# A change to a kernel

A Trainium2 kernel in raw Bass. Each change is traced through the code before it is run; then its result is given, and at the end why.

## The inputs

From the reference program:

~~~python
D_MODEL = 1024
BATCH = 1
SEQ = 1024
DEPTH = 1
DEC_BATCH = 1
DEC_SEQ = 32
PAST_LEN = 2048
CHUNK = 64
D_MIX = D_MODEL
D_MLSTM = D_MIX // 2
N_MLSTM_HEADS = 4
DH = D_MLSTM // N_MLSTM_HEADS
D_POOL = D_MIX - D_MLSTM
POOL_WINDOWS = (2, 4, 8, 16)
N_POOL_GROUPS = len(POOL_WINDOWS)
D_POOL_GROUP = D_POOL // N_POOL_GROUPS
POOL_STATE = max(POOL_WINDOWS) - 1
D_IN = 4 * D_MLSTM + 2 * N_MLSTM_HEADS + D_POOL
N_EXPERT_GROUPS = 4
EXPERTS_PER_GROUP = 4
N_EXPERTS = N_EXPERT_GROUPS * EXPERTS_PER_GROUP
TOP_K_INNER = 2
D_EXPERT = 512
EPS = 1e-6
M_INIT = -1e30
kernel_name = "hymba_mlstm_multipool_hiermoe_stream_step"
_drawn_inputs = setup_inputs
def setup_inputs(seed: int = 0) -> dict:
    key = jax.random.key(seed)
    ks = jax.random.split(key, 24)
    f32 = jnp.float32
    H = N_MLSTM_HEADS
    def nrm(k, shape, scale):
        return jax.random.normal(k, shape, f32) * scale
    b_gates = jnp.concatenate([nrm(ks[8], (DEPTH, H), 0.1),
                               jnp.linspace(3.0, 6.0, H, dtype=f32)[None, :] + nrm(ks[9], (DEPTH, H), 0.1)], axis=-1)
    return {
        'x_prompt': nrm(ks[0], (BATCH, SEQ, D_MODEL), 1.0),
        'x_sample': nrm(ks[1], (DEC_BATCH, DEC_SEQ, D_MODEL), 1.0),
        'state_mlstm_C': nrm(ks[2], (DEPTH, DEC_BATCH, H, DH, DH), 0.05),
        'state_mlstm_n': nrm(ks[3], (DEPTH, DEC_BATCH, H, DH), 0.05),
        'state_mlstm_m': nrm(ks[4], (DEPTH, DEC_BATCH, H), 1.0),
        'cache_pool': nrm(ks[5], (DEPTH, DEC_BATCH, POOL_STATE, D_POOL), 1.0),
        'norm1_g': 1.0 + nrm(ks[6], (DEPTH, D_MODEL), 0.02),
        'w_in': nrm(ks[7], (DEPTH, D_MODEL, D_IN), D_MODEL ** -0.5),
        'b_gates': b_gates,
        'mh_norm_g': 1.0 + nrm(ks[10], (DEPTH, D_MLSTM), 0.02),
        'pool_w': nrm(ks[11], (DEPTH, N_POOL_GROUPS, D_POOL_GROUP, D_POOL_GROUP), D_POOL_GROUP ** -0.5),
        'pool_scale': 1.0 + nrm(ks[12], (DEPTH, D_POOL), 0.1),
        'w_out': nrm(ks[13], (DEPTH, D_MIX, D_MODEL), D_MIX ** -0.5),
        'norm2_g': 1.0 + nrm(ks[14], (DEPTH, D_MODEL), 0.02),
        'w_router_group': nrm(ks[15], (DEPTH, D_MODEL, N_EXPERT_GROUPS), D_MODEL ** -0.5),
        'b_router_group': nrm(ks[16], (DEPTH, N_EXPERT_GROUPS), 0.01),
        'w_router_expert': nrm(ks[17], (DEPTH, D_MODEL, N_EXPERTS), D_MODEL ** -0.5),
        'b_router_expert': nrm(ks[18], (DEPTH, N_EXPERTS), 0.01),
        'w_gate': nrm(ks[19], (DEPTH, N_EXPERTS, D_MODEL, D_EXPERT), D_MODEL ** -0.5),
        'w_up': nrm(ks[20], (DEPTH, N_EXPERTS, D_MODEL, D_EXPERT), D_MODEL ** -0.5),
        'w_down': nrm(ks[21], (DEPTH, N_EXPERTS, D_EXPERT, D_MODEL), D_EXPERT ** -0.5),
        'norm_f_g': 1.0 + nrm(ks[22], (D_MODEL,), 0.02),
    }
def setup_inputs(seed=0):
    import zlib
    import numpy as np
    out = dict(_drawn_inputs(seed))
    spreads = {}
    factors = {'mh_norm_g': 3.517,
     'b_router_group': 5.02,
     'b_router_expert': 25.015,
     'norm_f_g': 8.017,
     'norm2_g': 3.296}
    for name, (base, spread) in spreads.items():
        noise = np.random.default_rng([zlib.crc32(name.encode()), seed]).standard_normal(out[name].shape)
        drawn = base * np.exp(spread * noise) if base else spread * noise
        out[name] = jnp.asarray(drawn.astype(out[name].dtype))
    for name, factor in factors.items():
        out[name] = (out[name] * factor).astype(out[name].dtype)
    return out
~~~

## The kernel

This version passes the check below. Parts that the changes do not touch are left out, as marked.

~~~python
import concourse.bass as bass
from concourse import mybir
from contextlib import ExitStack
def hymba_step(nc, x_prompt, x_sample, state_C, state_n, state_m, cache_pool, norm1_g, w_in, b_gates,
               mh_norm_g, pool_w, pool_scale, w_out, norm2_g, w_rg, b_rg, w_re, b_re,
               w_gate, w_up, w_down, norm_f_g,
               y_prompt, y_sample, C_prompt, n_prompt, m_prompt, pool_prompt,
               C_sample, n_sample, m_sample, pool_sample):
    F32, I32, U32 = mybir.dt.float32, mybir.dt.int32, mybir.dt.uint32
    ALU, ACT, AX = mybir.AluOpType, mybir.ActivationFunctionType, mybir.AxisListType
    P = 128
    D = x_prompt.shape[2]
    SEQ, DEC = x_prompt.shape[1], x_sample.shape[1]
    H, DH = state_C.shape[2], state_C.shape[3]
    DM = H * DH
    NG, GW = pool_w.shape[1], pool_w.shape[2]
    HIST = cache_pool.shape[2]
    DIN = w_in.shape[2]
    NE, FE = w_gate.shape[1], w_gate.shape[3]
    EG = w_rg.shape[2]
    EPG = NE // EG
    EPS = 1e-6
    M_INIT = -1e30
    KD = D // P
    KF = FE // P
    NT = SEQ // P + 1
    LAST = NT - 1
    ROWS = [P] * (NT - 1) + [DEC]
    TOK = SEQ + DEC
    V1 = DH + 1
    Q0, K0, V0, O0, G0, U0 = 0, DM, 2 * DM, 3 * DM, 4 * DM, 4 * DM + 2 * H
    HALF = 75
    BLOCK = 2 * HALF
    MAXB = -(-TOK // BLOCK)
    CAP = MAXB * BLOCK
    NB = NE + (2 * TOK - NE) // BLOCK
    TABLE = -(-(NE * CAP + BLOCK) // P) * P
    NR = EG + NE
    XB = ((0, 0, 3), (1, 3, 6), (4, 6, 8))
    YB = (0, 2, 1, 3)
    YQ = (0, 2, 1, 3)
    ids_d = nc.dram_tensor("ids_d", [TABLE, 1], I32).ap()
    h2_d = nc.dram_tensor("h2_d", [TOK, D], F32).ap()
    x1_d = nc.dram_tensor("x1_d", [TOK, D], F32).ap()
    YROWS = -(-NB * BLOCK // P) * P
    ye_d = nc.dram_tensor("ye_d", [YROWS, D], F32).ap()
    ctx = ExitStack()
    with ctx:
        def sb(name, shape, dt=F32):
            return ctx.enter_context(nc.sbuf_tensor(name, shape, dt))
        def sem(name):
            return ctx.enter_context(nc.semaphore(name))
        win = sb("win", [P, KD * DIN])
        win_v = win[:, :].rearrange("p (k n) -> p k n", k=KD)
# ... lines 55 to 63 left out
        qT = sb("qT", [P, 2, H, P])
        kT = sb("kT", [P, 2, H, P])
        vaug = sb("vaug", [P, 2, H, V1])
        sig = sb("sig", [P, 2, DM])
        ubuf = sb("ubuf", [P, 2, NG, HIST + P])
# ... lines 69 to 114 left out
        HM = sb("HM", [P, P])
# ... lines 116 to 142 left out
        RING = 4
# ... lines 144 to 150 left out
        B = [ctx.enter_context(nc.psum_tensor(f"bank{i}", [P, 512], F32)) for i in range(8)]
        def bank(i, rows, a, b):
            return B[i][0:rows, 0:a * b].rearrange("p (a b) -> p a b", a=a)
        x_in = [sem(f"x_in{i}") for i in range(4)]
        names = ["win_v", "win_o", "win_q", "win_k", "win_gu", "wout_in", "g1_in", "ident_ready", "yslot_ready", "small_in", "ids_zeroed", "ye_zeroed",
                 "consts", "pool_step", "act_step", "dve_step",
                 "rs0", "xn_ready", "xT_done", "hT_ready", "v_done", "v_ready", "o_done", "eo_ready",
                 "sig_ready", "q_done", "q_ready", "k_done", "k_ready", "g_done", "gz_ready",
                 "gexp", "gu1", "gln", "gl_ready", "gT_done", "gT_read", "scan_ready", "hexp",
                 "hmT_done", "hmt_ready", "dec4_ready", "dec_done", "dcy_ready", "abc_done", "d_ready", "st_done",
                 "p_ready", "pt_ready", "kt_done", "kw_ready", "num_done", "upd_done", "nsb_ready",
                 "state_ready", "hv_ready", "hs0", "hm_ready", "hmt2_done", "mixa_ready", "u_done",
                 "u_ready", "dlt_ready", "pm_done", "mixb_ready", "out0_done", "out_done", "x1_ready", "rs20",
                 "xn2_ready", "x1_stored", "h2_stored", "h2T_done", "h2T_ready", "lo_done",
                 "lo_read", "rexp_in", "rexp", "route_ready", "rank_done", "rank_read", "slot_ready",
                 "scat0", "scat1", "hist_done", "hist_ready", "ul_ready", "ulT_done", "ul_out",
                 "stores", "table_ready"]
        S = {n: sem(n) for n in names}
# ... lines 169 to 173 left out
        gx_done, gx_ready = sem("gx_done"), sem("gx_ready")
        gu_done = [sem("gu0_done"), sem("gu1_done")]
        silu_ready, hid_ready, d0_used = sem("silu_ready"), sem("hid_ready"), sem("d0_used")
        dn_done, yT_ready, yb_done = sem("dn_done"), sem("yT_ready"), sem("yb_done")
        y_act, y_dve = sem("y_act"), sem("y_dve")
        mixed, fs0, yo_ready, back = sem("mixed"), sem("fs0"), sem("yo_ready"), sem("back")
        def after(eng, name, count):
            eng.wait_ge(S[name], count)
        block = ctx.enter_context(nc.Block())
        SMALL = 13
        @block.sync
        def _(sp):
            def load_x(t):
                src = x_prompt[0, t * P:(t + 1) * P, :] if t < LAST else x_sample[0, :, :]
                sp.dma_start(xbuf[0:ROWS[t], t % 4, :], src).then_inc(x_in[t % 4], 16)
            load_x(0)
            w_src = w_in[0, :, :].rearrange("(k p) n -> p k n", p=P)
            for c, name in ((V0, "win_v"), (O0, "win_o"), (Q0, "win_q"), (K0, "win_k")):
                sp.dma_start(win_v[:, :, c:c + DM], w_src[:, :, c:c + DM]).then_inc(S[name], 16)
                if c == O0:
                    load_x(1)
            sp.dma_start(win_v[:, :, G0:DIN], w_src[:, :, G0:DIN]).then_inc(S["win_gu"], 16)
# ... lines 196 to 201 left out
            FH, DHALF = FE // 2, D // 2
            def load_gate_up(e, half):
                for n, (dst, src) in enumerate(((wg, w_gate), (wu, w_up))):
                    sp.dma_start(dst[:, :, half * FH:(half + 1) * FH],
                                 src[0, bass.ds(e, 1), :, half * FH:(half + 1) * FH].rearrange(
                                     "a (k p) f -> p (a k) f", p=P)).then_inc(w_loaded[2 * half + n], 16)
            def load_down(e, half):
                sp.dma_start(wd[:, :, half * DHALF:(half + 1) * DHALF],
                             w_down[0, bass.ds(e, 1), :, half * DHALF:(half + 1) * DHALF].rearrange(
                                 "a (k p) d -> p (a k) d", p=P)).then_inc(w_loaded[4 + half], 16)
            FILL = 4
            for t in range(NT):
                R = ROWS[t]
# ... lines 215 to 233 left out
            for st, Co, no in ((Cp, C_prompt, n_prompt), (Cs, C_sample, n_sample)):
                sp.dma_start(Co[0, 0].rearrange("h d v -> d h v"), st[:, :, 0:DH]).then_inc(S["stores"], 16)
                sp.dma_start(no[0, 0:1].rearrange("a h d -> d h a"), st[:, :, DH:V1],
                             allow_slow_non_contiguous=True).then_inc(S["stores"], 16)
# ... lines 238 to 260 left out
            def store_y(t):
                R = ROWS[t]
                sp.wait_ge(yo_ready, t + 1)
                dst = y_prompt[0, t * P:t * P + R, :] if t < LAST else y_sample[0, :, :]
                sp.dma_start(dst, yo[t % 2][0:R, :]).then_inc(y_out[t % 2], 16)
# ... lines 266 to 271 left out
        def _(pool):
            step = [0]
            def link(ins):
                step[0] += 1
                ins.then_inc(S["pool_step"], 1)
                pool.wait_ge(S["pool_step"], step[0])
# ... lines 278 to 299 left out
            def carry_wait():
                g.tensor_tensor(pad[:, 1:2], pad[:, 0:1], pad[:, 0:1], ALU.mult).then_inc(carried, 1)
            def pool_mean(t):
                R = ROWS[t]
# ... lines 304 to 310 left out
                if t >= LAST - 1:
                    g.tensor_copy(ulast[:, t - LAST + 1], cur[:, :, R:R + HIST]).then_inc(S["ul_ready"], 1)
                link(g.tensor_tensor(sA[:, :, 0:R + 14], cur[:, :, 0:R + 14], cur[:, :, 1:R + 15], ALU.add))
                link(g.tensor_tensor(sB[:, 1:, 0:R + 12], sA[:, 1:, 0:R + 12], sA[:, 1:, 2:R + 14], ALU.add))
# ... lines 315 to 326 left out
            def causal(t):
                R = ROWS[t]
                after(pool, "p_ready", t + 1)
                g.affine_select(out=dexp[0:R, :, 0:R], in_=dexp[0:R, :, 0:R], compare_op=ALU.is_ge, fill=0.0,
                                base=0, pattern=[[0, H], [1, R]], channel_multiplier=-1).then_inc(S["pt_ready"], 1)
            def scatter(t):
                R = ROWS[t]
                after(pool, "slot_ready", t + 1)
                for n, name in enumerate(("scat0", "scat1")):
                    g.indirect_dma_start(out=ids_d, out_offset=bass.IndirectOffsetOnAxis(
                        ap=slots[0:R, n, t:t + 1].bitcast(U32), axis=0),
                        in_=tokid[0:R, t:t + 1], in_offset=None).then_inc(S[name], 16)
                    after(pool, name, 16 * (t + 1))
# ... lines 340 to 348 left out
            def gather_tokens():
                for n in range(2):
                    g.indirect_dma_start(out=xg[:, n, :], out_offset=None, in_=h2_d,
                                         in_offset=bass.IndirectOffsetOnAxis(ap=idt[:, n:n + 1].bitcast(U32), axis=0)
                                         ).then_inc(gathered[n], 16)
            def load_ids(row):
                pool.dma_start(idt, ids_d[bass.ds(row, BLOCK), :].rearrange("(p c) a -> p (c a)", p=HALF)
                               ).then_inc(ids_in, 16)
# ... lines 357 to 379 left out
            for t in range(NT):
                R = ROWS[t]
                if t >= RING:
                    pool.wait_ge(mixed, 2 * (t - RING + 1))
                for n, dst in enumerate((ya, yb)):
                    g.indirect_dma_start(out=dst[t % RING][0:R, :], out_offset=None, in_=ye_d,
                                         in_offset=bass.IndirectOffsetOnAxis(
# ... lines 387 to 389 left out
        def _(act):
            step = [0]
            def link(ins):
                step[0] += 1
                ins.then_inc(S["act_step"], 1)
                act.wait_ge(S["act_step"], step[0])
            a = nc.scalar
            def rsqrt_start(src, rows, c, n, scale, done):
                link(a.activation(sm[0:rows, c:c + n], src, ACT.Ln, bias=epst[0:rows, :], scale=scale))
                a.activation(sm[0:rows, c + n:c + 2 * n], sm[0:rows, c:c + n], ACT.Exp, scale=-0.5).then_inc(S[done], 1)
            def norm_in(t):
                R = ROWS[t]
                act.wait_ge(x_in[t % 4], 16 * (t // 4 + 1))
                after(act, "xn_ready", t)
                after(act, "xT_done", t)
                link(a.activation(xn[0:R, :], xbuf[0:R, t % 4, :], ACT.Square, accum_out=sm[0:R, 0:1]))
                rsqrt_start(sm[0:R, 0:1], R, 1, 1, 1.0 / D, "rs0")
            def v_o(t):
                R, b = ROWS[t], t % 2
                after(act, "v_done", t + 1)
                a.activation(vaug[0:R, b, :, 0:DH], bank(2, R, H, DH), ACT.Copy).then_inc(S["v_ready"], 1)
                after(act, "o_done", t + 1)
                if t >= 2:
                    after(act, "hm_ready", t - 1)
                a.activation(sig[0:R, b, :], B[3][0:R, :], ACT.Exp, scale=-1.0).then_inc(S["eo_ready"], 1)
            def decay_matrix(t):
                R = ROWS[t]
                after(act, "abc_done", t + 1)
                after(act, "hmt_ready", t + 1)
                after(act, "num_done", t)
                for h in range(H):
                    last = a.activation(dexp[0:R, h, 0:R], bank(4, R, H, R)[:, h], ACT.Exp, bias=hmt[0:R, h:h + 1])
                last.then_inc(S["d_ready"], 1)
            def route_exps(t):
                R = ROWS[t]
                after(act, "rexp_in", t + 1)
                a.activation(rt[0:R, 24:28], rt[0:R, 20:24], ACT.Exp, accum_out=rt[0:R, 28:29])
                a.activation(rt[0:R, 30:31], rt[0:R, 29:30], ACT.Exp).then_inc(S["rexp"], 1)
            def q_k(t):
                R, b = ROWS[t], t % 2
                after(act, "q_done", t + 1)
                a.activation(qT[:, b, :, 0:R], bank(2, P, H, R), ACT.Copy).then_inc(S["q_ready"], 1)
                after(act, "k_done", t + 1)
                a.activation(kT[:, b, :, 0:R], bank(3, P, H, R), ACT.Copy, scale=DH ** -0.5).then_inc(S["k_ready"], 1)
            def gates_u(t):
                R, b = ROWS[t], t % 2
                after(act, "gz_ready", t + 1)
                a.activation(sm[0:R, 60:64], sm[0:R, 56:60], ACT.Exp, scale=-1.0).then_inc(S["gexp"], 1)
                after(act, "gu1", t + 1)
                a.activation(sm[0:R, 68:72], sm[0:R, 64:68], ACT.Ln).then_inc(S["gln"], 1)
                after(act, "u_done", t + 1)
                after(act, "dlt_ready", t)
                a.activation(ubuf[:, b, :, HIST:HIST + R], bank(2, P, NG, R), ACT.Copy).then_inc(S["u_ready"], 1)
            def head_norm(t):
                R = ROWS[t]
                after(act, "hv_ready", t + 1)
                for h in range(H):
                    link(a.activation(nsb[0:R, h, 0:DH], isb[0:R, h, 0:DH], ACT.Square, accum_out=sm[0:R, 16 + h:17 + h]))
                rsqrt_start(sm[0:R, 16:20], R, 20, H, 1.0 / DH, "hs0")
            def head_exps(t):
                R = ROWS[t]
                mprev = m0p[:, :] if t == 0 else m0s[:, :] if t == LAST else mrun[:, (t - 1) % 2, P - 1:P]
                after(act, "scan_ready", t + 1)
                a.activation(HM[32:32 + H, 0:R], A4[:, 0:R], ACT.Exp, bias=mprev)
                a.activation(HM[64:64 + H, 0:R], mrun[:, t % 2, 0:R], ACT.Exp, scale=-1.0)
                a.activation(HM[96:96 + H, 0:R], HM[0:H, 0:R], ACT.Exp, bias=A4[:, R - 1:R])
                a.activation(dec1[:, :], A4[:, R - 1:R], ACT.Exp, bias=mprev).then_inc(S["hexp"], 1)
            def mix_a(t):
                R = ROWS[t]
                after(act, "hmt2_done", t + 1)
                a.activation(mixT[:, 0:H, 0:R], bank(4, P, H, R), ACT.Copy).then_inc(S["mixa_ready"], 1)
            def norm_2(t):
                R = ROWS[t]
                after(act, "x1_ready", 2 * t + 2)
                after(act, "xn2_ready", t)
                after(act, "h2_stored", 16 * t)
                after(act, "h2T_done", t)
                link(a.activation(xn2[0:R, :], xbuf[0:R, t % 4, :], ACT.Square, accum_out=sm[0:R, 8:9]))
                rsqrt_start(sm[0:R, 8:9], R, 9, 1, 1.0 / D, "rs20")
            def small(dst, src):
                act.dma_start(dst, src, allow_slow_non_contiguous=True).then_inc(S["small_in"], 16)
# ... lines 471 to 512 left out
            with act.Fori(1, nblocks + 1) as j:
                for f in range(KF):
                    act.wait_ge(gu_done[f // 2], 2 * j + (f % 2 + 1))
                    act.wait_ge(hid_ready, 4 * j + max(f - 1, 0))
                    a.activation(sgl[:, f % 2, :], B[2 + f % 2][:, 0:BLOCK], ACT.Silu).then_inc(silu_ready, 1)
                for n, (m0, m1) in enumerate(((0, 3), (3, 6), (6, 8))):
                    act.wait_ge(dn_done, 3 * j + (n + 1))
                    a.activation(yT[:, m0:m1, :], bank(5 + n, P, m1 - m0, BLOCK), ACT.Copy).then_inc(yT_ready, 1)
                act.wait_ge(y_stored, 16 * j)
                for q in (1, 3):
                    act.wait_ge(yb_done, 4 * j + (YQ.index(q) + 1))
                    a.activation(yrow[:, q // 2, 512:1024], B[YB[q]][0:HALF, :], ACT.Copy).then_inc(y_act, 1)
                act.wait_ge(y_act, 2 * j + 2)
                act.wait_ge(y_dve, 2 * j + 2)
# ... lines 527 to 530 left out
            for t in range(NT):
                R = ROWS[t]
# ... lines 533 to 537 left out
                link(a.activation(sm[0:R, c + 1:c + 2], sm[0:R, c:c + 1], ACT.Ln, bias=epst[0:R, :], scale=1.0 / D))
                a.activation(sm[0:R, c + 2:c + 3], sm[0:R, c + 1:c + 2], ACT.Exp, scale=-0.5).then_inc(fs0, 1)
        @block.vector
        def _(dve):
            step = [0]
            def link(ins):
                step[0] += 1
                ins.then_inc(S["dve_step"], 1)
                dve.wait_ge(S["dve_step"], step[0])
            v = nc.vector
            def wide(x, shape):
                return x.unsqueeze(2).broadcast_to(shape)
            def newton(rows, ss, y0, c, n, scale):
                t1, t2 = sm[0:rows, c:c + n], sm[0:rows, c + n:c + 2 * n]
                link(v.tensor_scalar(t1, ss, scale, EPS, ALU.mult, ALU.add))
                link(v.tensor_tensor(t2, y0, y0, ALU.mult))
                link(v.tensor_tensor(t2, t2, t1, ALU.mult))
                link(v.tensor_scalar(t2, t2, -0.5, 1.5, ALU.mult, ALU.add))
                link(v.tensor_tensor(t1, t2, y0, ALU.mult))
                return t1
            def norm_x(t):
                R = ROWS[t]
                after(dve, "rs0", t + 1)
                r = newton(R, sm[0:R, 0:1], sm[0:R, 2:3], 3, 1, 1.0 / D)
                after(dve, "xT_done", t)
                v.tensor_scalar(xn[0:R, :], xbuf[0:R, t % 4, :], r, None, ALU.mult).then_inc(S["xn_ready"], 1)
            def h_evac(t):
                R = ROWS[t]
                after(dve, "xT_done", t + 1)
                after(dve, "u_done", t)
                for n in range(2):
                    last = v.tensor_tensor(hT[:, 4 * n:4 * n + 4, 0:R], bank(n, P, 4, R),
                                           wide(g1[:, 4 * n:4 * n + 4], [P, 4, R]), ALU.mult)
                last.then_inc(S["hT_ready"], 1)
            def h2_evac(t):
                R = ROWS[t]
                after(dve, "h2T_done", t + 1)
                after(dve, "lo_done", t)
                for n in range(2):
                    last = v.tensor_tensor(h2T[:, 4 * n:4 * n + 4, 0:R], bank(n, P, 4, R),
                                           wide(g2[:, 4 * n:4 * n + 4], [P, 4, R]), ALU.mult)
                last.then_inc(S["h2T_ready"], 1)
            def sigmoid_o(t):
                R, b = ROWS[t], t % 2
                after(dve, "eo_ready", t + 1)
                link(v.tensor_scalar(sig[0:R, b, :], sig[0:R, b, :], 1.0, None, ALU.add))
                link(v.reciprocal(sig[0:R, b, :], sig[0:R, b, :]))
                link(v.tensor_tensor(sig[0:R, b, :], sig[0:R, b, :], mhg[0:R, :], ALU.mult))
            def mix_start(t):
                R = ROWS[t]
                after(dve, "hmT_done", t + 1)
                after(dve, "d_ready", t)
                v.tensor_copy(hmt[0:R, :], B[7][0:R, 0:P]).then_inc(S["hmt_ready"], 1)
                after(dve, "dec_done", t + 1)
                v.tensor_copy(dcy[:, :], B[0][:, 0:H]).then_inc(S["dcy_ready"], 1)
                after(dve, "kt_done", t + 1)
                dve.wait_ge(S["hmt_ready"], t + 1)
                v.tensor_tensor(kw[0:R, :, :], bank(6, R, H, DH), wide(hmt[0:R, 96:96 + H], [R, H, DH]),
                                ALU.mult).then_inc(S["kw_ready"], 1)
                after(dve, "st_done", t + 1)
                after(dve, "d_ready", t + 1)
                v.tensor_tensor(dexp[0:R, :, 0:R], bank(5, R, H, R), dexp[0:R, :, 0:R], ALU.mult).then_inc(S["p_ready"], 1)
            def logits(t):
                R = ROWS[t]
                after(dve, "lo_done", t + 1)
                v.tensor_tensor(rt[0:R, 0:NR], B[7][0:R, 0:NR], brt[0:R, :], ALU.add).then_inc(S["lo_read"], 1)
                dve.wait_ge(S["lo_read"], t + 1)
            def first_max(R, src, mx, onehot, tmp):
                link(v.tensor_reduce(out=mx, in_=src, axis=AX.X, op=ALU.max))
                link(v.tensor_tensor(tmp, src, mx.broadcast_to([R, 4]), ALU.is_equal))
                link(v.scalar_tensor_tensor(out=tmp, in0=tmp, scalar=-8.0, in1=iof[0:R, 0:4], op0=ALU.mult, op1=ALU.add))
                link(v.tensor_reduce(out=rt[0:R, 159:160], in_=tmp, axis=AX.X, op=ALU.min))
                link(v.tensor_tensor(onehot, tmp, rt[0:R, 159:160].broadcast_to([R, 4]), ALU.is_equal))
            def routing(t):
                R = ROWS[t]
                r = rt[0:R]
                lg, lgs = rt[0:R, 0:EG], rt[0:R, 20:24]
                goh, oh1, oh2, tmp = rt[0:R, 32:36], rt[0:R, 36:40], rt[0:R, 40:44], rt[0:R, 44:48]
                les, les2 = rt[0:R, 48:52], rt[0:R, 52:56]
                mg, m1, m2 = rt[0:R, 56:57], rt[0:R, 57:58], rt[0:R, 58:59]
                cube = rt[0:R, 64:64 + NE]
                first_max(R, lg, mg, goh, tmp)
                link(v.tensor_tensor(lgs, lg, mg.broadcast_to([R, EG]), ALU.subtract))
                link(v.tensor_tensor(cube.rearrange("p (e g) -> p e g", e=EPG),
                                     rt[0:R, EG:NR].rearrange("p (g e) -> p e g", e=EPG),
                                     goh.unsqueeze(1).broadcast_to([R, EPG, EG]), ALU.mult))
                link(v.tensor_reduce(out=les, in_=cube.rearrange("p (e g) -> p e g", e=EPG), axis=AX.X, op=ALU.add))
                first_max(R, les, m1, oh1, tmp)
                link(v.scalar_tensor_tensor(out=les2, in0=oh1, scalar=M_INIT, in1=les, op0=ALU.mult, op1=ALU.add))
                first_max(R, les2, m2, oh2, tmp)
                v.tensor_tensor(rt[0:R, 29:30], m2, m1, ALU.subtract).then_inc(S["rexp_in"], 1)
                for n, o in enumerate((oh1, oh2)):
                    link(v.tensor_tensor(oh[0:R, t, n, :].rearrange("p (g e) -> p g e", e=EPG),
                                         wide(goh, [R, EG, EPG]), o.unsqueeze(1).broadcast_to([R, EG, EPG]), ALU.mult))
                v.tensor_tensor(oh[0:R, t, 2, :], oh[0:R, t, 0, :], oh[0:R, t, 1, :], ALU.add).then_inc(S["route_ready"], 1)
                after(dve, "rexp", t + 1)
                link(v.scalar_tensor_tensor(out=rt[0:R, 60:61], in0=rt[0:R, 30:31], scalar=1.0, in1=rt[0:R, 28:29],
                                            op0=ALU.add, op1=ALU.mult))
                link(v.reciprocal(gates[0:R, 0, t:t + 1], rt[0:R, 60:61]))
                link(v.tensor_tensor(gates[0:R, 1, t:t + 1], gates[0:R, 0, t:t + 1], rt[0:R, 30:31], ALU.mult))
            def places(t):
                R = ROWS[t]
                after(dve, "rank_done", t + 1)
                place = rt[0:R, 80:96]
                link(v.tensor_tensor(place, B[7][0:R, 0:NE], cnt[0:R, :], ALU.add))
                link(v.tensor_tensor(place, place, ecap[0:R, :], ALU.add))
                v.tensor_tensor(cnt[:, :], B[7][:, NE:2 * NE], cnt[:, :], ALU.add).then_inc(S["rank_read"], 1)
                for n in range(2):
                    link(v.tensor_tensor(rt[0:R, 96 + 16 * n:112 + 16 * n], oh[0:R, t, n, :], place, ALU.mult))
                    link(v.tensor_reduce(out=slotf[0:R, n, t:t + 1], in_=rt[0:R, 96 + 16 * n:112 + 16 * n], axis=AX.X, op=ALU.add))
                v.tensor_copy(slots[0:R, :, t:t + 1], slotf[0:R, :, t:t + 1]).then_inc(S["slot_ready"], 1)
            def numerators(t):
                R = ROWS[t]
                after(dve, "upd_done", t + 1)
                after(dve, "hmt2_done", t)
                inter = hmt[0:R, 32:32 + H]
                h3 = B[6][0:R, 0:3 * V1].rearrange("p (a b) -> p a b", a=3)
                link(v.tensor_tensor(isb[0:R, 0:3, :], bank(4, R, 3, V1), wide(inter[:, 0:3], [R, 3, V1]), ALU.mult))
                link(v.tensor_tensor(isb[0:R, 3:4, :], h3[:, 0:1], wide(inter[:, 3:4], [R, 1, V1]), ALU.mult))
                v.tensor_tensor(nsb[0:R, 0:3, :], bank(5, R, 3, V1), isb[0:R, 0:3, :], ALU.add)
                v.tensor_tensor(nsb[0:R, 3:4, :], h3[:, 1:2], isb[0:R, 3:4, :], ALU.add).then_inc(S["nsb_ready"], 1)
                st = Cs if t == LAST else Cp
                for h in range(H):
                    src = B[6][:, 2 * V1:3 * V1] if h == 3 else bank(1, P, 3, V1)[:, h]
                    last = v.scalar_tensor_tensor(out=st[:, h, :], in0=st[:, h, :], scalar=dcy[:, h:h + 1], in1=src,
                                                  op0=ALU.mult, op1=ALU.add)
                last.then_inc(S["state_ready"], 1)
            def gate_logs(t):
                R = ROWS[t]
                gz, az, e, u, lnu = (sm[0:R, c:c + n] for c, n in ((48, 8), (56, 4), (60, 4), (64, 4), (68, 4)))
                nd, ru = sm[0:R, 72:76], sm[0:R, 76:80]
                z = gz[:, H:2 * H]
                after(dve, "g_done", t + 1)
                link(v.tensor_tensor(gz, B[7][0:R, 0:2 * H], bgt[0:R, :], ALU.add))
                v.scalar_tensor_tensor(out=az, in0=z, scalar=-1.0, in1=z, op0=ALU.mult, op1=ALU.max).then_inc(S["gz_ready"], 1)
                after(dve, "gT_done", t)
                link(v.tensor_copy(glg[0:R, 0:H], gz[:, 0:H]))
                after(dve, "gexp", t + 1)
                v.tensor_scalar(u, e, 1.0, None, ALU.add).then_inc(S["gu1"], 1)
                dve.wait_ge(S["gu1"], t + 1)
                link(v.scalar_tensor_tensor(out=nd, in0=u, scalar=1.0, in1=e, op0=ALU.subtract, op1=ALU.subtract))
                link(v.reciprocal(ru, u))
                link(v.tensor_tensor(nd, nd, ru, ALU.mult))
                after(dve, "gln", t + 1)
                link(v.tensor_tensor(nd, lnu, nd, ALU.subtract))
                v.scalar_tensor_tensor(out=glg[0:R, H:2 * H], in0=z, scalar=0.0, in1=nd, op0=ALU.min,
                                       op1=ALU.subtract).then_inc(S["gl_ready"], 1)
            def head_out(t):
                R, b = ROWS[t], t % 2
                den = sm[0:R, 88:92]
                dve.wait_ge(S["nsb_ready"], t + 1)
                raw = nsb[0:R, :, DH:V1]
                link(v.scalar_tensor_tensor(out=den.unsqueeze(2), in0=raw, scalar=-1.0, in1=raw, op0=ALU.mult, op1=ALU.max))
                link(v.tensor_tensor(den, den, hmt[0:R, 64:64 + H], ALU.max))
                link(v.reciprocal(den, den))
                v.tensor_tensor(isb[0:R, :, 0:DH], nsb[0:R, :, 0:DH], wide(den, [R, H, DH]), ALU.mult).then_inc(S["hv_ready"], 1)
                after(dve, "hs0", t + 1)
                r = newton(R, sm[0:R, 16:20], sm[0:R, 24:28], 28, H, 1.0 / DH)
                link(v.tensor_tensor(isb[0:R, :, 0:DH], isb[0:R, :, 0:DH], wide(r, [R, H, DH]), ALU.mult))
                v.tensor_tensor(isb[0:R, :, 0:DH], isb[0:R, :, 0:DH], sig[0:R, b, :].rearrange("p (h d) -> p h d", h=H),
                                ALU.mult).then_inc(S["hm_ready"], 1)
            def scans(t):
                R, b = ROWS[t], t % 2
                mprev = m0p[:, :] if t == 0 else m0s[:, :] if t == LAST else mrun[:, (t - 1) % 2, P - 1:P]
                after(dve, "gT_done", t + 1)
                v.tensor_copy(gt[:, :, 0:R], B[7][0:H, 0:2 * P].rearrange("p (a b) -> p a b", a=2)[:, :, 0:R]
                              ).then_inc(S["gT_read"], 1)
                dve.wait_ge(S["gT_read"], t + 1)
                gi, lf = gt[:, 0, 0:R], gt[:, 1, 0:R]
                link(v.tensor_tensor_scan(bcs[:, 0:R], ones[0:H, 0:R], lf, 0.0, ALU.mult, ALU.add))
                link(v.tensor_tensor_scan(mrun[:, b, 0:R], lf, gi, mprev, ALU.add, ALU.max))
                after(dve, "abc_done", t)
                link(v.tensor_tensor(A4[:, 0:R], bcs[:, 0:R], mrun[:, b, 0:R], ALU.subtract))
                if t >= LAST - 1:
                    link(v.tensor_copy(mfin[:, t - LAST + 1:t - LAST + 2], mrun[:, b, R - 1:R]))
                after(dve, "hmT_done", t)
                v.tensor_tensor(HM[0:H, 0:R], gi, bcs[:, 0:R], ALU.subtract).then_inc(S["scan_ready"], 1)
                after(dve, "hexp", t + 1)
                after(dve, "dec_done", t)
                v.tensor_scalar(dec4[:, :], ident[0:H, 0:H], dec1[:, :], None, ALU.mult).then_inc(S["dec4_ready"], 1)
            def mix_b(t):
                R = ROWS[t]
                after(dve, "pm_done", t + 1)
                after(dve, "out_done", t)
                v.tensor_tensor(mixT[:, H:H + NG, 0:R], bank(0, P, NG, R), wide(psc[:, :], [P, NG, R]),
                                ALU.mult).then_inc(S["mixb_ready"], 1)
            def residual(t):
                R = ROWS[t]
                for n, (name, b) in enumerate((("out0_done", 3), ("out_done", 2))):
                    after(dve, name, t + 1)
                    v.tensor_tensor(xbuf[0:R, t % 4, 512 * n:512 * n + 512], B[b][0:R, :],
                                    xbuf[0:R, t % 4, 512 * n:512 * n + 512], ALU.add).then_inc(S["x1_ready"], 1)
                after(dve, "rs20", t + 1)
                r = newton(R, sm[0:R, 8:9], sm[0:R, 10:11], 11, 1, 1.0 / D)
                after(dve, "h2_stored", 16 * t)
                after(dve, "h2T_done", t)
                v.tensor_scalar(xn2[0:R, :], xbuf[0:R, t % 4, :], r, None, ALU.mult).then_inc(S["xn2_ready"], 1)
# ... lines 735 to 739 left out
            after(dve, "g1_in", 16)
            h_evac(0)
            after(dve, "consts", 1)
            link(v.tensor_copy(iof[:, :], ioi[:, :]))
            link(v.tensor_scalar(ecap[:, :], iof[:, 0:NE], float(CAP), None, ALU.mult))
            for n in range(NG):
                link(v.tensor_scalar(inv0[:, n, :], iof[:, 1:17], float(2 << n), None, ALU.min))
            link(v.reciprocal(inv0[:, :, :], inv0[:, :, :]))
            after(dve, "small_in", 16 * SMALL)
            for i in range(NT + 2):
                if i + 1 < NT:
                    norm_x(i + 1)
                if 2 <= i:
                    h2_evac(i - 2)
                if 2 <= i:
                    logits(i - 2)
                if 1 <= i <= NT:
                    mix_start(i - 1)
                if i < NT:
                    sigmoid_o(i)
                if 2 <= i:
                    routing(i - 2)
                    places(i - 2)
                if 1 <= i <= NT:
                    mix_b(i - 1)
                    numerators(i - 1)
                if i == 0:
                    after(dve, "hist_done", 1)
                    v.tensor_copy(hist_s[:, :, :], bank(5, P, NG, HIST)).then_inc(S["hist_ready"], 1)
                if i < NT:
                    gate_logs(i)
                if 1 <= i <= NT:
                    head_out(i - 1)
                if i < NT:
                    scans(i)
                if i + 1 < NT:
                    h_evac(i + 1)
                if 1 <= i <= NT:
                    residual(i - 1)
            after(dve, "ulT_done", 1)
            for n in range(2):
                last = v.tensor_copy(uout[:, n, :], B[4 + n][0:HIST, :])
            last.then_inc(S["ul_out"], 1)
            NJ = NB + 1
# ... lines 784 to 788 left out
            link(v.tensor_reduce(out=nb, in_=big, axis=AX.X, op=ALU.add))
            link(v.tensor_scalar(nb[:, 0:1], nb[:, 0:1], 1.0, None, ALU.max))
            link(v.tensor_tensor_scan(ci, ones[:, 0:NE], nb, 0.0, ALU.mult, ALU.add))
            link(v.tensor_tensor(bs, ci, nb, ALU.subtract))
# ... lines 793 to 797 left out
            link(v.tensor_reduce(out=ej, in_=tab[:, :, :], axis=AX.X, op=ALU.add))
            link(v.tensor_scalar(ej, ej, float(NE - 1), None, ALU.min))
            link(v.tensor_tensor(tab[:, :, :], iof[0:1, 0:NE].unsqueeze(1).broadcast_to([1, NJ, NE]), wide(ej, [1, NJ, NE]), ALU.is_equal))
            link(v.tensor_tensor(tab[:, :, :], tab[:, :, :], bs.unsqueeze(1).broadcast_to([1, NJ, NE]), ALU.mult))
# ... lines 802 to 810 left out
            def gather_evac(j):
                for n, (b, k0, k1) in enumerate(XB):
                    dve.wait_ge(gx_done, 3 * j + (n + 1))
                    v.tensor_tensor(xgT[:, k0:k1, :], bank(b, P, k1 - k0, BLOCK), wide(g2[:, k0:k1], [P, k1 - k0, BLOCK]),
                                    ALU.mult).then_inc(gx_ready, 1)
# ... lines 816 to 834 left out
            def combine(t):
                R = ROWS[t]
                for n, src in enumerate((ya, yb)):
                    dve.wait_ge(yrows[n][t % RING], 16 * (t // RING + 1))
                    v.scalar_tensor_tensor(out=xa[t][0:R, :], in0=src[t % RING][0:R, :], scalar=gates[0:R, n, t:t + 1],
                                           in1=xa[t][0:R, :], op0=ALU.mult, op1=ALU.add).then_inc(mixed, 1)
                    dve.wait_ge(mixed, 2 * t + n + 1)
            def norm_out(t):
                R, b, c = ROWS[t], t % 2, 8 * (t % 2)
                dve.wait_ge(fs0, t + 1)
                r = newton(R, sm[0:R, c:c + 1], sm[0:R, c + 2:c + 3], c + 3, 1, 1.0 / D)
                if t >= 2:
                    dve.wait_ge(y_out[b], 16 * (t // 2))
                v.scalar_tensor_tensor(out=yo[b][0:R, :], in0=xa[t][0:R, :], scalar=r, in1=nfg[0:R, :],
                                       op0=ALU.mult, op1=ALU.mult).then_inc(yo_ready, 1)
# ... lines 850 to 856 left out
        def _(pe):
            def mm(out, lhsT, rhs, first=True, last=True):
                return nc.tensor.matmul(out, lhsT, rhs, start=first, stop=last)
            def transposed(b, src, rows, name, n=4, sems=S):
                for k in range(n):
                    ins = nc.tensor.transpose(bank(b, P, n, rows)[:, k], src[:, k * P:(k + 1) * P], ident[0:rows, 0:rows])
                if name:
                    ins.then_inc(S[name], 1)
            def x_transposes(t):
                R = ROWS[t]
                after(pe, "xn_ready", t + 1)
                if t >= 1:
                    after(pe, "dcy_ready", t - 1)
                    after(pe, "mixb_ready", t - 1)
                transposed(0, xn[0:R, 0:512], R, None)
                after(pe, "state_ready", max(t - 1, 0))
                transposed(1, xn[0:R, 512:1024], R, "xT_done")
            def h2_transposes(t):
                R = ROWS[t]
                after(pe, "xn2_ready", t + 1)
                after(pe, "hT_ready", min(t + 3, NT))
                after(pe, "mixb_ready", t + 1)
                after(pe, "state_ready", t + 1)
                transposed(0, xn2[0:R, 0:512], R, None)
                transposed(1, xn2[0:R, 512:1024], R, "h2T_done")
            def rows_by(b, t, c, w, name):
                R = ROWS[t]
                for k in range(KD):
                    last = mm(B[b][0:R, 0:w], hT[:, k, 0:R], win_v[:, k, c:c + w], k == 0, k == KD - 1)
                last.then_inc(S[name], 1)
            def cols_by(b, t, c, name):
                R = ROWS[t]
                for n in range(4):
                    for k in range(KD):
                        last = mm(bank(b, P, 4, R)[:, n], win_v[:, k, c + n * P:c + (n + 1) * P], hT[:, k, 0:R],
                                  k == 0, k == KD - 1)
                last.then_inc(S[name], 1)
            def mix_start(t):
                R, b = ROWS[t], t % 2
                after(pe, "hexp", t + 1)
                after(pe, "lo_read", max(t, 0))
                nc.tensor.transpose(B[7][0:R, 0:P], HM[:, 0:R], ident[:, :]).then_inc(S["hmT_done"], 1)
                after(pe, "mixa_ready", t)
                for h in range(H):
                    last = mm(bank(4, R, H, R)[:, h], sel[:, h, 0:R], A4[:, 0:R])
                last.then_inc(S["abc_done"], 1)
                after(pe, "dec4_ready", t + 1)
                after(pe, "h2T_ready", t)
                after(pe, "hT_ready", min(t + 2, NT))
                after(pe, "mixb_ready", t)
                mm(B[0][:, 0:H], ones[0:H, :], dec4[:, :]).then_inc(S["dec_done"], 1)
                after(pe, "hist_ready", 1)
                after(pe, "k_ready", t + 1)
                after(pe, "nsb_ready", t)
                for h in range(H):
                    last = mm(bank(5, R, H, R)[:, h], kT[:, b, h, 0:R], qT[:, b, h, 0:R])
                last.then_inc(S["st_done"], 1)
                after(pe, "state_ready", t)
                for h in range(H):
                    last = nc.tensor.transpose(bank(6, R, H, DH)[:, h], kT[:, b, h, 0:R], ident[:, :])
                last.then_inc(S["kt_done"], 1)
            def mix_sums(t):
# ... lines 919 to 923 left out
                for h in range(H):
                    mm(h3[0:R, 0] if h == 3 else bank(4, R, 3, V1)[:, h], qT[:, b, h, 0:R], st[:, h, :])
                after(pe, "pt_ready", t + 1)
                for h in range(H):
                    last = mm(h3[0:R, 1] if h == 3 else bank(5, R, 3, V1)[:, h], dexp[0:R, h, 0:R], vaug[0:R, b, h, :])
                last.then_inc(S["num_done"], 1)
                after(pe, "h2T_ready", t)
                for h in range(H):
                    last = mm(h3[:, 2] if h == 3 else bank(1, P, 3, V1)[:, h], kw[0:R, h, :], vaug[0:R, b, h, :])
                last.then_inc(S["upd_done"], 1)
            def gates_u(t):
                after(pe, "rank_read", max(t - 1, 0))
                after(pe, "hmt_ready", t)
                rows_by(7, t, G0, 2 * H, "g_done")
                after(pe, "q_ready", t + 1)
                cols_by(2, t, U0, "u_done")
            def gate_transposes(t):
                R = ROWS[t]
                after(pe, "gl_ready", t + 1)
                for n in range(2):
                    last = nc.tensor.transpose(B[7][0:H, n * P:n * P + R], glg[0:R, n * H:(n + 1) * H], ident[0:R, 0:R])
                last.then_inc(S["gT_done"], 1)
            def pool_mix(t):
                R = ROWS[t]
                after(pe, "dlt_ready", t + 1)
                after(pe, "dcy_ready", t + 1)
                for n in range(NG):
                    last = mm(bank(0, P, NG, R)[:, n], poolw[:, n, :], dlt[:, n, 0:R])
                last.then_inc(S["pm_done"], 1)
            def out_of_pool(t, i):
                R = ROWS[t]
                after(pe, "mixb_ready", t + 1)
                after(pe, "k_ready", min(i + 1, NT))
                after(pe, "u_ready", min(i + 1, NT))
                after(pe, "x1_ready", 2 * t)
                after(pe, "wout_in", 16)
                for n, b in enumerate((3, 2)):
                    for k in range(H, KD):
                        mm(B[b][0:R, :], mixT[:, k, 0:R], wout[:, k, 512 * n:512 * n + 512], k == H, False)
            def head_transposes(t):
                R = ROWS[t]
                after(pe, "hm_ready", t + 1)
                after(pe, "nsb_ready", t + 1)
                for h in range(H):
                    last = nc.tensor.transpose(bank(4, P, H, R)[:, h], isb[0:R, h, 0:DH], ident[0:R, 0:R])
                last.then_inc(S["hmt2_done"], 1)
            def out_of_heads(t):
                R = ROWS[t]
                after(pe, "mixa_ready", t + 1)
                for n, (b, name) in enumerate(((3, "out0_done"), (2, "out_done"))):
                    for k in range(H):
                        last = mm(B[b][0:R, :], mixT[:, k, 0:R], wout[:, k, 512 * n:512 * n + 512], False, k == H - 1)
                    last.then_inc(S[name], 1)
            def router(t):
                R = ROWS[t]
                after(pe, "h2T_ready", t + 1)
                after(pe, "gT_read", min(t + 2, NT))
                after(pe, "rank_read", t)
                after(pe, "hmt_ready", min(t + 1, NT))
                for k in range(KD):
                    last = mm(B[7][0:R, 0:NR], h2T[:, k, 0:R], wr[:, k, :], k == 0, k == KD - 1)
                last.then_inc(S["lo_done"], 1)
            def ranks(t):
                R = ROWS[t]
                after(pe, "route_ready", t + 1)
                after(pe, "hmt_ready", min(t + 2, NT))
                mm(B[7][0:R, 0:NE], ustrict[0:R, 0:R], oh[0:R, t, 2, :])
                mm(B[7][:, NE:2 * NE], ones[0:R, :], oh[0:R, t, 2, :]).then_inc(S["rank_done"], 1)
            after(pe, "ident_ready", 1)
            x_transposes(0)
            for i in range(NT + 2):
                if i < NT:
                    after(pe, "hT_ready", i + 1)
                    after(pe, "x1_ready", 2 * max(i - 1, 0))
                    after(pe, "win_v", 16)
                    rows_by(2, i, V0, DM, "v_done")
                if 2 <= i:
                    h2_transposes(i - 2)
                if i < NT:
                    after(pe, "win_o", 16)
                    rows_by(3, i, O0, DM, "o_done")
                if 2 <= i:
                    router(i - 2)
                if 1 <= i <= NT:
                    mix_start(i - 1)
                if i < NT:
                    after(pe, "win_q", 16)
                    after(pe, "v_ready", i + 1)
                    cols_by(2, i, Q0, "q_done")
                    after(pe, "win_k", 16)
                    after(pe, "eo_ready", i + 1)
                    cols_by(3, i, K0, "k_done")
                if i == 0:
                    after(pe, "consts", 1)
                    after(pe, "small_in", 16 * SMALL)
                    for n in range(NG):
                        last = nc.tensor.transpose(bank(5, P, NG, HIST)[:, n], cach[:, n * GW:(n + 1) * GW],
                                                   ident[0:HIST, 0:HIST])
                    last.then_inc(S["hist_done"], 1)
                if 2 <= i:
# ... lines 1024 to 1061 left out
            with pe.Fori(1, nblocks + 1) as j:
                pe.wait_ge(gx_ready, 3 * j + 3)
                for f in range(KF):
                    if f % 2 == 0:
                        for n in range(2):
                            pe.wait_ge(w_loaded[f + n], 16 * j)
                    pe.wait_ge(hid_ready, 4 * j + max(f - 1, 0))
                    if f < 2:
                        pe.wait_ge(y_act, 2 * j + (f - 1))
# ... lines 1071 to 1098 left out
_INS = ['x_prompt', 'x_sample', 'state_mlstm_C', 'state_mlstm_n', 'state_mlstm_m', 'cache_pool', 'norm1_g', 'w_in',
        'b_gates', 'mh_norm_g', 'pool_w', 'pool_scale', 'w_out', 'norm2_g', 'w_router_group', 'b_router_group',
        'w_router_expert', 'b_router_expert', 'w_gate', 'w_up', 'w_down', 'norm_f_g']
def kernel(**inputs):
# ... lines 1103 to 1108 left out
    for name in _INS:
        a = _np.ascontiguousarray(inputs[name])
        arrays[f"in_{name}"] = a
        args.append(nc.dram_tensor(f"in_{name}", a.shape, _mybir.dt.from_np(a.dtype), kind="ExternalInput").ap())
# ... lines 1113 to 1118 left out
    for i, shape in enumerate(shapes):
        args.append(nc.dram_tensor(f"out_{i}", shape, _mybir.dt.float32, kind="ExternalOutput").ap())
# ... lines 1121 to 1124 left out
~~~

## The check

Each version is built for the chip and then run in the instruction-level simulator with its race detector on. The run must end, and the outputs must be finite and agree with the reference within bounds. A version can fail by a data race, a semaphore race, a deadlock, NaN or inf, wrong values, a read of memory that it has not written, or a refusal by the build. The simulator fills memory that was never written with NaN and refuses most reads of bytes that still belong to an earlier tile. The race detector takes semaphore waits and drains, with what follows from them, as order. Queue order serves between TensorE's matmuls and transposes, except in the row-tile case below; on another engine it does not order a compute instruction's write after an earlier compute instruction's read, whatever the distance. It also counts as data races, when nothing orders them, two engines on one PSUM bank and 32-partition quadrant, reads included; two matmuls from different row tiles of one tiling mode into one bank and quadrant; and two Pool instructions in which different Q7 cores both read or both write the same 16 partitions, the cores being counted from each operand's start partition. A wait on an engine's compute instruction covers its earlier compute instructions. Most reads of SBUF or PSUM bytes last written under another tensor's name are refused, padding included.

## Change 1, to the kernel above

~~~diff
--- before.py
+++ after.py
@@ -755,11 +755,11 @@
                     logits(i - 2)
                 if 1 <= i <= NT:
                     mix_start(i - 1)
-                if i < NT:
-                    sigmoid_o(i)
                 if 2 <= i:
                     routing(i - 2)
                     places(i - 2)
+                if i < NT:
+                    sigmoid_o(i)
                 if 1 <= i <= NT:
                     mix_b(i - 1)
                     numerators(i - 1)
@@ -770,10 +770,10 @@
                     gate_logs(i)
                 if 1 <= i <= NT:
                     head_out(i - 1)
+                if i + 1 < NT:
+                    h_evac(i + 1)
                 if i < NT:
                     scans(i)
-                if i + 1 < NT:
-                    h_evac(i + 1)
                 if 1 <= i <= NT:
                     residual(i - 1)
             after(dve, "ulT_done", 1)
@@ -954,10 +954,11 @@
                 R = ROWS[t]
                 after(pe, "mixb_ready", t + 1)
                 after(pe, "k_ready", min(i + 1, NT))
-                after(pe, "u_ready", min(i + 1, NT))
                 after(pe, "x1_ready", 2 * t)
                 after(pe, "wout_in", 16)
                 for n, b in enumerate((3, 2)):
+                    if b == 2:
+                        after(pe, "u_ready", min(i + 1, NT))
                     for k in range(H, KD):
                         mm(B[b][0:R, :], mixT[:, k, 0:R], wout[:, k, 512 * n:512 * n + 512], k == H, False)
             def head_transposes(t):
~~~

### Trace

1. Hunks, in order.
 - DVE loop: `sigmoid_o(i)` moves behind `routing(i - 2)` and `places(i - 2)`. It touches `sig`, `mhg`, eo_ready and dve_step.
 - DVE loop: `h_evac(i + 1)` moves ahead of `scans(i)`. It touches hT, banks 0, 1 and 7, hT_ready, gT_read, scan_ready, hexp and dec4_ready.
 - PE `out_of_pool`: the u_ready wait moves from before both banks to before bank 2 only.

2. Could `sigmoid_o` after routing block? It waits eo_ready i+1, from ACT's `v_o(i)`. PE's `cols_by(3, i, K0, ...)` waits for that ACT increment, not for the DVE result. `routing` and `places` use rt, oh, gates, cnt and slots, never sig. The reader `head_out(i)` runs one trip later in DVE order, and `sigmoid_o` ends each operation with `link`, a semaphore wait. The next write of the same half by ACT waits `hm_ready` t-1. The move closes.

3. Bank 3 in `out_of_pool(i-1, i)`: its previous contents are k of tile i, and `after(pe, "k_ready", min(i + 1, NT))` stands before the loop. Bank 2 holds u of tile i, and u_ready min(i+1, 9) now stands directly before its first matmul. At i=1 that is u_ready>=2, at i=5 it is 6, at i=9 it is 9. Bank 3 never held u. This hunk keeps the needed order.

4. Does `h_evac(i+1)` overwrite hT early? It waits xT_done i+2 and u_done i+1. The u columns follow v, o, q, k and g of tile i on PE, so all readers of hT are finished. The scans use bcs, mrun, A4, HM and gt; no overlap. Bank 7 stays guarded: `router(i-1)` waits gT_read i+1, and at trip 1 `mix_start(0)` waits hexp 1, which follows scan_ready.

5. Deadlock? `h_evac(i+1)` needs `x_transposes(i+1)`, whose printed waits are xn_ready i+2, dcy_ready i, mixb_ready i and state_ready i. DVE has issued all of these before the new position. Its place among PE's calls lies in the omitted lines 1024 to 1061, and the ACT call order in 471 to 512. No printed line closes a cycle.

6. What did hT_ready imply before, that it no longer implies? Previously hT_ready i+2 followed all of `scans(i)`, including `after(dve, "hexp", t + 1)`. ACT's `head_exps(i)` must come after `gates_u(i)`'s gate-log work: scan_ready needs gT_done, then gl_ready, then gln. The u copy directly follows the Ln in that same function, so hexp i+1 covers the ACT read of bank 2. Now hT_ready i+2 carries no hexp.

7. Who uses bank 2 next? On a middle trip i=4, `out_of_pool(3, 4)` waits u_ready 5 before bank 2, so PE already has the order before `rows_by(2, 5, V0, ...)`. On the last tile, trip 8, `out_of_pool(7, 8)` waits 9. Trip 0 has no `out_of_pool`, since tile -1 does not exist.

8. Trip 0 to trip 1, by numbers. PE runs `cols_by(2, 0, U0, "u_done")`, making u_done 1. ACT reads it with `a.activation(ubuf..., bank(2, P, NG, R), ACT.Copy)`, making u_ready 1. PE's trip 1 starts with hT_ready>=2, x1_ready>=0 and win_v>=16, then writes B[2][0:128, 0:512]. hT_ready 2 now comes from `h_evac(1)`, after xT_done 2, u_done 1 and the finished gate_logs(0).

9. Does another chain cover that copy? gl_ready 1 reaches only gln, issued before the copy. k_ready and q_ready also precede it. xn_ready 2 needs rs0 2, but `norm_x(1)` precedes `gate_logs(0)` on DVE, whose gz_ready feeds ACT's `gates_u(0)`; thus that norm is before the copy. `mix_start(0)`'s hexp 1 comes after `rows_by(2, 1, ...)`. dlt_ready 1 is consumed by `pool_mix(0)`, a tile-0 mixing call; its call line is omitted. None of the printed chains orders the ACT read before PE's write.

10. The Trainium skill's PSUM page says two engines on one bank and quadrant at once collide, and asks for a semaphore guard by bank. Here ACT reads all four quadrants of bank 2 while PE may start v of tile 1 there. The matmul may also replace u before ACT reads it.

11. Weighing: hunks one and three close. The second loses the hexp ordering for tile 0's u, with an unordered PE write after an ACT read of bank 2 at trip 1. An unprinted u_ready wait could rescue it. A race report is forecast before any value comparison; deadlock through hidden call order is a smaller risk.

Verdict before the run: it fails with a data race (chance of passing: 17 in 100).

### Result

The version failed with a data race.

~~~text
PsumBankConflict: PSUM bank conflict (core 0): PE WRITE(bank2) and the earlier Activation READ(bank2) both use PSUM bank 2, partitions 0-31, and nothing orders them: the earlier instruction is Activation instruction #27 and engine PE is only synchronized with Activation instructions through #26.
Prior Instruction I-761 : ACT Activation wait:S[dlt_ready]>=0 out=[dt.float32@ubuf_set+15:[[1144, 128], [143, 4], [1, 128]]] in=[dt.float32@bank2_set:[[512, 128], [1, 512]], 0, 1, 0] func=ActivationFunctionType.Copy  update:S[u_ready]++1
Current Instruction I-3716 :  PE Matmult wait:S[win_v]>=16 out=[dt.float32@bank2_set:[[512, 128], [1, 512]]] in=[dt.float32@win_set+1024:[[20544, 128], [1, 512]], dt.float32@hT_set:[[1024, 128], [1, 128]]] start_tensor_calc=True stop_tensor_calc=False tile_size=(128, 128) tile_position=(0, 0) 
~~~

## Trying a fix

Steps 8 and 9 found this: I-761, Activation #27, is the `u_ready` copy of tile 0's u, and I-3716 is `rows_by(2, 1, V0, ...)`, synchronized only through #26. PE needs `u_ready` 1 directly before that overwrite; `h_evac` can keep its early position.

~~~diff
--- before.py
+++ after.py
@@ -997,4 +997,5 @@
                     after(pe, "hT_ready", i + 1)
                     after(pe, "x1_ready", 2 * max(i - 1, 0))
+                    after(pe, "u_ready", i)
                     after(pe, "win_v", 16)
                     rows_by(2, i, V0, DM, "v_done")
~~~

At trip 1 the wait asks for `u_ready` 1, which the tile 0 copy itself supplies; trip 0 asks for zero and later trips match the earlier `out_of_pool` waits. The old `hexp` chain already demanded that copy, so the wait adds no new cycle. Bank 7 keeps its `gT_read` and `hexp` waits. What remains is the moved `h_evac` against left-out calls, where another lost order or a deadlock could have been hidden. Chance of passing: 88 in 100.

The patched version passed the check.

The pass confirms that the wait on `u_ready` orders the overwrite, and that the early `h_evac` and the two other moves run through with it; the patched version was not run on a chip. The patch cures the fault: PE now really waits for the read. It takes back no line of the change and gives up only the start of v of tile 1 before tile 0's u is read. No run tested the other hunks alone.

## Why change 1 failed

The deciding rule is in the check: a wait or drain, with what follows from it, must order two engines that use one PSUM bank and quadrant. The Trainium skill's PSUM page says such an overlap raises `PSUM_COLLISION` and spoils reads. Before the change, `h_evac(1)` followed `scans(0)`, so its increment passed that `hexp` wait on to PE. A chip could be harmed, depending on timing; not run.

The trace in hindsight. The forecast was right. Step 6 decided it by naming the lost `hexp` wait, and steps 8 and 9 carried it to tile 0's u at trip 1. Step 6's last sentence is too wide: from trip 1 on, `hT_ready` i+2 still carries `hexp` i from `scans(i-1)`; what it lost is `hexp` i+1. The result settles step 11's doubt: no hidden wait came to the rescue before trip 1, neither on `u_ready` nor on any other semaphore that follows the copy. Steps 4, 5, 7 and 9 lean on left-out lines: the place of PE's `gates_u(i)` after k, of `x_transposes(i+1)`, of `out_of_pool(3, 4)`, of `pool_mix(0)` and the ACT call order behind "k_ready and q_ready also precede it". Step 7's cover on later trips is not proved by printed lines, and the patched version does not test it, because its wait stands on every trip from 1 to 8. Step 5's deadlock doubt is settled: the patched version keeps the early `h_evac`, adds a wait and still ends.

To carry over. When a semaphore increment is moved ahead of a wait on its own engine, list what that wait had passed on to the increment's consumers, and check the first trip separately, where later-stage waits are absent or are for 0.
